# A change to a kernel

A Trainium2 kernel in Tile for eight cores. Each change is traced through the code before it is run; then its result is given, and at the end why.

## The inputs

From the reference program:

~~~python
D_MODEL = 2048
BATCH = 1
SEQ = 512
DEPTH = 1
CHUNK = 64
MEM_LEN = 256
H_A = 16
HKV_A = 2
G_A = H_A // HKV_A
HD_A = 64
WINDOW = 128
W_CH = WINDOW // CHUNK
H_B = 16
HD_B = 64
QBLK = 128
H_C = 4
HD_C = 256
NUM_BUCKETS = 32
MAX_DISTANCE = 128
A_Q = H_A * HD_A
A_KV = HKV_A * HD_A
B_W = H_B * HD_B
C_W = H_C * HD_C
N_BRANCH = 3
BRANCH_W = 1024
LN_EPS = 1e-5
SPLIT_SIZES = (A_Q, A_KV, A_KV, A_Q,
               B_W, B_W, B_W, H_B, B_W,
               C_W, C_W,
               N_BRANCH * D_MODEL)
N_IN = sum(SPLIT_SIZES)
kernel_name = "hybrid_swa_sink_fox_memxattn_deepnorm"
_drawn_inputs = setup_float32
def setup_float32(seed: int = 0) -> dict:
    key = jax.random.key(0)
    ks = jax.random.split(key, 16)
    beta = (8.0 * DEPTH) ** -0.25
    f32 = jnp.float32
    x = jax.random.normal(ks[0], (BATCH, SEQ, D_MODEL), f32)
    mem = jax.random.normal(ks[1], (BATCH, MEM_LEN, D_MODEL), f32)
    ln_in_g = 1.0 + 0.02 * jax.random.normal(ks[2], (D_MODEL,), f32)
    ln_in_b = 0.02 * jax.random.normal(ks[3], (D_MODEL,), f32)
    rel_table = 0.5 * jax.random.normal(ks[4], (NUM_BUCKETS, H_A), f32)
    col_scale = jnp.concatenate([
        jnp.ones((A_Q + A_KV,), f32), jnp.full((A_KV,), beta, f32), jnp.ones((A_Q + 2 * B_W,), f32),
        jnp.full((B_W,), beta, f32), jnp.ones((H_B + B_W + 2 * C_W + N_BRANCH * D_MODEL,), f32)])
    w_in = jax.random.normal(ks[5], (DEPTH, D_MODEL, N_IN), f32) * (D_MODEL ** -0.5) * col_scale
    b_gate = 0.02 * jax.random.normal(ks[6], (DEPTH, N_BRANCH, D_MODEL), f32)
    b_forget = jnp.linspace(1.0, 6.0, H_B, dtype=f32)[None, :] + 0.1 * jax.random.normal(ks[7], (DEPTH, H_B), f32)
    sinks = 0.5 * jax.random.normal(ks[8], (DEPTH, H_A), f32)
    mkv_scale = jnp.concatenate([jnp.ones((C_W,), f32), jnp.full((C_W,), beta, f32)])
    w_mem_kv = jax.random.normal(ks[9], (DEPTH, D_MODEL, 2 * C_W), f32) * (D_MODEL ** -0.5) * mkv_scale
    w_branch = jax.random.normal(ks[10], (DEPTH, N_BRANCH, BRANCH_W, D_MODEL), f32) * (BRANCH_W ** -0.5) * beta
    w_out = jax.random.normal(ks[11], (DEPTH, D_MODEL, D_MODEL), f32) * (D_MODEL ** -0.5) * beta
    ln_g = 1.0 + 0.02 * jax.random.normal(ks[12], (DEPTH, D_MODEL), f32)
    ln_b = 0.02 * jax.random.normal(ks[13], (DEPTH, D_MODEL), f32)
    return {"x": x, "mem": mem, "ln_in_g": ln_in_g, "ln_in_b": ln_in_b, "rel_table": rel_table,
            "w_in": w_in, "b_gate": b_gate, "b_forget": b_forget, "sinks": sinks,
            "w_mem_kv": w_mem_kv, "w_branch": w_branch, "w_out": w_out, "ln_g": ln_g, "ln_b": ln_b}
def setup_float32(seed=0):
    import zlib
    import numpy as np
    out = dict(_drawn_inputs(seed))
    spreads = {}
    factors = {'mem': 8.0,
     'ln_in_g': 2.772,
     'ln_in_b': 2.939,
     'rel_table': 8.0,
     'b_gate': 8.0,
     'b_forget': 147.072,
     'sinks': 200.0,
     'w_mem_kv': 8.0,
     'ln_g': 24.551,
     'ln_b': 23.453}
    for name, (base, spread) in spreads.items():
        noise = np.random.default_rng([zlib.crc32(name.encode()), seed]).standard_normal(out[name].shape)
        drawn = base * np.exp(spread * noise) if base else spread * noise
        out[name] = __import__('jax').numpy.asarray(drawn.astype(out[name].dtype))
    for name, factor in factors.items():
        out[name] = (out[name] * factor).astype(out[name].dtype)
    return out
def setup_inputs():
    return {k: jnp.asarray(v).astype(jnp.bfloat16) for k, v in setup_float32(0).items()}
~~~

## The kernel

This version passes the check below.

~~~python
import numpy as np
from concourse import mybir
import concourse.bass as bass
from concourse.libnrt import PhysicalAddress
from concourse.replica_groups import get_dma_mask_from_physical, logical_to_physical_core_id
BF = mybir.dt.bfloat16
F16 = mybir.dt.float16
F32 = mybir.dt.float32
ACT = mybir.ActivationFunctionType
ALU = mybir.AluOpType
AX = mybir.AxisListType
GROUPS = [list(range(8))]
AQ, AK, AV, AG = 0, 1024, 1152, 1280
BQ, BK, BV, BFO, BG = 2304, 3328, 4352, 5376, 5392
CQ, CG, MG = 6416, 7440, 8464
EPS = 1e-5
NEG = -1e30
ALPHA = 2.0 ** 0.25
_HALF = [15] * 37 + [14] * 27 + [13] * 18 + [12] * 14 + [11] * 9 + [10] * 7 + [9] * 4 + [8] * 4
_BUCKETS = _HALF + [7, 6, 5, 4, 3, 2, 1, 0] + [17, 18, 19, 20, 21, 22, 23] + [24] * 4 + [25] * 4 + [26] * 7 + [27] * 9 + [28] * 14 + [29] * 18
def input_shard_spec():
    return {"x": (None, ("core_a", "core_b", "hbm"), None)}
def _consts():
    p = np.arange(128)
    ident = np.eye(128, dtype=np.float32)
    same64 = (p[:, None] % 64 == p[None, :] % 64).astype(np.float32) * 0.5
    same32 = (p[:, None] % 32 == p[None, :] % 32).astype(np.float32) * 0.25
    sgn = np.zeros((128, 8), np.float32)
    sgn[:, 0] = np.where(p < 64, 1.0, -1.0)
    sgn[:, 1] = np.where(p // 32 < 2, 1.0, -1.0)
    sgn[:, 2] = np.where(p // 32 % 2 == 0, 1.0, -1.0)
    sgn[:, 3] = sgn[:, 1] * sgn[:, 2]
    selg = [
        ((p[:, None] // 64 == 0) & (p[:, None] % 64 == 32 * g + p[None, :] % 32)).astype(np.float32)
        for g in (0, 1)
    ]
    cmask = np.where(p[None, :] > p[:, None], NEG, 0.0).astype(np.float32)
    tri = (p[:, None] <= np.arange(512)[None, :]).astype(np.float32)
    oneh = np.zeros((128, 192), np.float32)
    for d, b in enumerate(_BUCKETS):
        oneh[b, d] = 1.0
    epsr = np.zeros((128, 8), np.float32)
    epsr[:, 1] = EPS
    early = np.concatenate([ident, same64, sgn, epsr], 1)
    late = np.concatenate([cmask, tri, oneh, selg[0], selg[1], same32], 1)
    return early.astype(np.float32), late.astype(np.float32)
KO = [j + 8 * h + 2 * i for i in range(4) for h in range(2) for j in range(2)]
def _slot(k):
    j = k % 8
    return j // 2, 2 * (j % 2) + k // 8
def _route(logical, node, rank):
    src = logical_to_physical_core_id(logical, node)
    dst = logical_to_physical_core_id(logical - logical % 8 + rank, node)
    pa = PhysicalAddress.from_phys(dst, node_id=node)
    return pa, get_dma_mask_from_physical(src, dst)
class _InOrder:
    def __init__(self, tc, eng):
        self._tc, self._eng = tc, eng
    def __getattr__(self, name):
        f = getattr(self._eng, name)
        def call(*a, **k):
            r = f(*a, **k)
            if r is not None and hasattr(r, "ins"):
                self._tc.keep_in_program_order(r)
            return r
        return call
def kernel(tc, ins, outs):
    nc = tc.nc
    assert len(_BUCKETS) == 191
    out = outs[0]
    w = ins["w_in"][0].rearrange("(k p) c -> p k c", p=128)
    wm = ins["w_mem_kv"][0].rearrange("(k p) c -> p k c", p=128)
    wb = ins["w_branch"][0].rearrange("n (k p) c -> p n k c", p=128)
    wo = ins["w_out"][0].rearrange("(k p) c -> p k c", p=128)
    x = ins["x"][0]
    mem = ins["mem"][0]
    early_d = nc.inline_tensor(_consts()[0], name="early")
    late_d = nc.inline_tensor(_consts()[1], name="late")
    relv_d = nc.dram_tensor("relv", (2, 128, 192), F32)
    pe, ve, ac, po, sp = (_InOrder(tc, e) for e in (nc.tensor, nc.vector, nc.scalar, nc.gpsimd, nc.sync))
    import contextlib
    with contextlib.ExitStack() as es:
        cp = es.enter_context(tc.sbuf_pool(name="const", bufs=1))
        ep = es.enter_context(tc.sbuf_pool(name="ev", bufs=4))
        m2 = es.enter_context(tc.sbuf_pool(name="m2", bufs=12))
        m1 = es.enter_context(tc.sbuf_pool(name="m1", bufs=18))
        wp = es.enter_context(tc.sbuf_pool(name="wts", bufs=20))
        pacc = es.enter_context(tc.psum_pool(name="pacc", bufs=4))
        psc = es.enter_context(tc.psum_pool(name="psc", bufs=2))
        ptr = es.enter_context(tc.psum_pool(name="ptr", bufs=2))
        def acc(cols=512):
            return pacc.tile([128, cols], F32, tag="acc", name="acc")
        def big(shape, dt, name):
            return m2.tile(shape, dt, tag="t", name=name)
        def mid(shape, dt, name):
            return m1.tile(shape, dt, tag="t", name=name)
        def small(shape, name, dt=F32):
            return cp.tile(shape, dt, name=name)
        xt = big([128, 1024], BF, "xt")
        xsrc = x[:, :].rearrange("t (h c) -> h t c", h=2)
        for h in range(2):
            (sp if h == 0 else ac).dma_start(out=xt[64 * h:64 * h + 64, :], in_=xsrc[h])
        early = cp.tile([128, 272], F32, name="early_s")
        sp.dma_start(out=early[:], in_=early_d[:, :])
        vecs = cp.tile([32, 128], BF, name="vecs")
        ac.dma_start(out=vecs[0:16, :], in_=ins["ln_in_g"].rearrange("(k p) -> k p", p=128))
        ac.dma_start(out=vecs[16:32, :], in_=ins["ln_in_b"].rearrange("(k p) -> k p", p=128))
        pid = nc.sync.partition_id()
        pidv = nc.vector.partition_id()
        bgv = cp.tile([6, 128], BF, name="bgv")
        def wload(src, off, name):
            t = wp.tile([128, 16, 128], BF, tag="w", name=name)
            sp.dma_start(out=t[:], in_=src[:, :, bass.ds(off, 128)])
            return lambda k: t[:, k, :]
        def wload256(src, off, name):
            ts = []
            for i in range(2):
                t = wp.tile([128, 8, 256], BF, tag="w", name=f"{name}{i}")
                sp.dma_start(out=t[:], in_=src[:, 8 * i:8 * i + 8, bass.ds(off, 256)])
                ts.append(t)
            return lambda k, c: ts[k // 8][:, k % 8, c]
        hd_c = pid // 2
        wbk = wload(w, pid * 128 + BK, "wbk")
        t1cols = [(BG, 128, 0), (AG, 128, 128), (BV, 128, 256), (BFO, 2, 384)]
        wt1 = [None] * 4
        for i in (0, 2, 1, 3):
            wt1[i] = wp.tile([128, 4, 386], BF, tag="w", name=f"wt1{i}")
        def t1_load(i, cols):
            for off, wd, o in cols:
                sp.dma_start(out=wt1[i][:, :, o:o + wd], in_=w[:, 4 * i:4 * i + 4, bass.ds(pid * wd + off, wd)])
        with nc.allow_non_contiguous_dma(reason="two forget columns"):
            t1_load(0, t1cols)
        def gate_loads(src, dst):
            ve.tensor_copy(dst, src)
        identf = early[:, 0:128]
        mhalf = small([128, 1], "mhalf")
        ve.memset(mhalf[:], -0.5)
        akT = cp.tile([128, 576], BF, name="akT")
        ve.memset(akT[:, 0:64], 0.0)
        avs = cp.tile([128, 8, 64], BF, name="avs")
        ve.memset(avs[0:64, 0, :], 0.0)
        sgn = early[:, 256:264]
        epsr = early[:, 264:272]
        def rstats(bn, sel, sg, name):
            ns = sg.shape[1] + 1
            st = small([128, 1 + ns], name + "st")
            ve.bn_aggr(out=st[:, 0:2], in_=bn[:])
            ve.tensor_scalar(out=st[:, 2:], in0=sg, scalar1=st[:, 0:1], scalar2=None, op0=ALU.mult)
            ps = psc.tile([128, 1 + ns], F32, tag="s", name=name + "ps")
            pe.matmul(ps[:], sel, st[:], start=True, stop=True, skip_group_check=True)
            mr = small([128, 1 + ns], name + "mr")
            ve.tensor_tensor(out=mr[:], in0=ps[:], in1=epsr[:, 0:1 + ns], op=ALU.add)
            va = small([128, 1], name + "va")
            if ns == 2:
                ve.scalar_tensor_tensor(out=va[:], in0=mr[:, 2:3], scalar=mr[:, 2:3], in1=mr[:, 1:2], op0=ALU.mult, op1=ALU.add)
            else:
                ve.tensor_tensor(out=mr[:, 2:], in0=mr[:, 2:], in1=mr[:, 2:], op=ALU.mult)
                ve.tensor_reduce(out=va[:], in_=mr[:, 1:], op=ALU.add, axis=AX.X)
            r = small([128, 1], name + "rs")
            po.tensor_tensor(out=r[:], in0=va[:], in1=mhalf[:], op=ALU.pow)
            return mr[:, 0:1], r
        lxbn = small([128, 2, 6], "lxbn")
        for i in range(2):
            ve.bn_stats(out=lxbn[:, i, :], in_=xt[:, i * 512:(i + 1) * 512])
        xmean, xr = rstats(lxbn, early[:, 128:256], sgn[:, 0:1], "lx")
        identb = cp.tile([128, 128], BF, name="identb")
        ve.tensor_copy(identb[:], identf)
        identh = cp.tile([128, 128], F16, name="identh")
        ve.tensor_copy(identh[:], identf)
        pv = ptr.tile([128, 32], BF, tag="t", name="pv")
        pe.transpose(pv[:], vecs[:], identb[0:32, 0:32])
        gb = cp.tile([128, 32], F32, name="gb")
        ac.copy(gb[:], pv[:])
        xn = big([128, 1024], F16, "xn")
        hT = [cp.tile([128, 4, 8, 64], F16, name=f"hT{i}") for i in range(4)]
        hown = [cp.tile([128, 4, 64], F16, name=f"hsb{i}") for i in range(4)]
        pxt = [psc.tile([128, 4, 2, 64], F16, tag="s", name="pxt") for i in range(2)]
        for i in range(4):
            ve.tensor_scalar(out=xn[:, i * 256:(i + 1) * 256], in0=xt[:, i * 256:(i + 1) * 256], scalar1=xmean, scalar2=xr[:], op0=ALU.subtract, op1=ALU.mult)
        for j in range(8):
            pe.transpose(pxt[j // 4][:, j % 4].rearrange("p a b -> p (a b)"), xn[:, j * 128:(j + 1) * 128], identh[:])
        for i in range(4):
            for n, (j, h) in enumerate(((2 * i, 0), (2 * i, 1), (2 * i + 1, 0), (2 * i + 1, 1))):
                k = j + 8 * h
                dst, src = hown[i][:, _slot(k)[1], :], pxt[j // 4][:, j % 4, h, :]
                if n == 3 or (n == 1 and i % 2 == 1):
                    ac.activation(dst, src, ACT.Identity, scale=gb[:, k:k + 1], bias=gb[:, 16 + k:17 + k])
                else:
                    ve.tensor_scalar(out=dst, in0=src, scalar1=gb[:, k:k + 1], scalar2=gb[:, 16 + k:17 + k], op0=ALU.mult, op1=ALU.add)
        with tc.collective(replica_groups=GROUPS, shared_outs=[t[:] for t in hT], sems=4) as cc:
            incs = [cc.remote_dma_broadcast_einops(hT[i][:], hown[i][:], remote_sem=cc.sems[i], repeat="R p k f -> S p k R f") for i in range(4)]
            for i in range(4):
                cc.wait_inc(cc.sems[i], incs[i], acquire=[hT[i][:]])
        gate_loads(hown[3][0:1, 0, 0:1], wt1[2][0:1, 0, 0:1])
        with nc.allow_non_contiguous_dma(reason="two forget columns"):
            for i in (2, 1, 3):
                t1_load(i, t1cols)
        wbq = wload(w, pid * 128 + BQ, "wbq")
        bfg = cp.tile([128, 2], BF, name="bfg")
        sp.dma_start(out=bfg[:], in_=ins["b_forget"][0:1, bass.ds(pid * 2, 2)].to_broadcast([128, 2]))
        late = wp.tile([128, 640], F32, tag="w", name="late_s")
        sp.dma_start(out=late[:], in_=late_d[:, 0:640])
        wakv = wload256(w, AK, "wakv")
        waq = wload(w, pid * 128 + AQ, "waq")
        late2 = cp.tile([128, 576], F32, name="late2_s")
        sp.dma_start(out=late2[:], in_=late_d[:, 640:1216])
        snk = cp.tile([128, 2], BF, name="snk")
        sp.dma_start(out=snk[:], in_=ins["sinks"][0:1, bass.ds(pid * 2, 2)].to_broadcast([128, 2]))
        relt = cp.tile([32, 2], BF, name="relt")
        with nc.allow_non_contiguous_dma(reason="two table columns"):
            sp.dma_start(out=relt[:], in_=ins["rel_table"][:, bass.ds(pid * 2, 2)])
        for n in range(3):
            sp.dma_start(out=bgv[2 * n:2 * n + 2, :],
                         in_=ins["b_gate"][0, n:n + 1, bass.ds(pid * 256, 256)].rearrange("o (a p) -> (o a) p", p=128))
        memn = wp.tile([128, 2048], BF, tag="w", name="memn")
        sp.dma_start(out=memn[:], in_=mem[bass.ds((pid % 2) * 128, 128), :])
        wmk = wload256(wm, hd_c * 256, "wmk")
        wmv = wload256(wm, hd_c * 256 + 1024, "wmv")
        rows = {}
        def load_row(nm, src):
            t = cp.tile([128, 512], BF, name=nm)
            for q in range(4):
                sp.dma_start(out=t[32 * q:32 * q + 32, :], in_=src[q * 512:(q + 1) * 512].unsqueeze(0).to_broadcast([32, 512]))
            rows[nm] = t
        def evac(dst, scale=None):
            def f(ps):
                if scale is None:
                    ac.copy(dst, ps[:])
                else:
                    ac.mul(dst, ps[:], scale)
            return f
        def group(ps_ap, lhs, rhs, ks, ps=None, done=None):
            for k in ks:
                pe.matmul(ps_ap, lhs(k), rhs(k), start=k == KO[0], stop=k == KO[15], skip_group_check=True)
                yield 1
            if done:
                done(ps)
        def run(g):
            for _ in g:
                pass
        mkv = cp.tile([128, 512], F16, name="mkv")
        def hmov(k):
            i, sl = _slot(k)
            return hT[i][:, sl, :, :].rearrange("p r f -> p (r f)")
        def hsta(k, t):
            i, sl = _slot(k)
            return hT[i][:, sl, 2 * t:2 * t + 2, :].rearrange("p r f -> p (r f)")
        def ctype(lhs, done):
            ps = acc()
            yield from group(ps[:], lhs, hmov, KO, ps, done)
        bkT = mid([128, 512], BF, "bkT")
        run(ctype(wbk, evac(bkT[:])))
        gate_ab = big([128, 4, 256], BF, "gate_ab")
        bv = cp.tile([128, 4, 128], BF, name="bv")
        zt = small([128, 4, 2], "zt")
        pst = [acc(386) for _ in range(4)]
        for i in (0, 2, 1, 3):
            for t in range(4):
                run(group(pst[t][:], lambda k: hsta(k, t), lambda k: wt1[i][:, k % 4, :], range(4 * i, 4 * i + 4)))
        zmin = small([128, 8], "zmin")
        zf = zt[:].rearrange("p t h -> p (t h)")
        for t in range(4):
            ve.tensor_tensor(out=zt[:, t, :], in0=pst[t][:, 384:386], in1=bfg[:], op=ALU.add)
            th = mid([128, 256], F32, "th")
            ac.activation(th[:], pst[t][:, 0:256], ACT.Tanh, scale=0.5)
            if t == 3:
                ve.tensor_scalar(out=zmin[:], in0=zf, scalar1=-1.0, scalar2=None, op0=ALU.mult)
                ve.tensor_tensor(out=zmin[:], in0=zmin[:], in1=zf, op=ALU.min)
            ve.scalar_tensor_tensor(out=gate_ab[:, t, :], in0=th[:], scalar=1.0, in1=pst[t][:, 0:256], op0=ALU.add, op1=ALU.mult)
            ve.tensor_copy(bv[:, t, :], pst[t][:, 256:384])
        ez = small([128, 8], "ez")
        ac.activation(ez[:], zmin[:], ACT.Exp)
        lz = small([128, 8], "lz")
        ac.activation(lz[:], ez[:], ACT.Ln, bias=1.0)
        nl = small([128, 8], "nl")
        ve.tensor_scalar(out=nl[:], in0=zf, scalar1=0.0, scalar2=-1.0, op0=ALU.min, op1=ALU.mult)
        ve.tensor_tensor(out=nl[:], in0=nl[:], in1=lz[:], op=ALU.add)
        nlh = small([128, 8], "nlh", F16)
        ve.tensor_copy(nlh[:], nl[:])
        cmask = cp.tile([128, 128], BF, name="cmask")
        po.tensor_copy(cmask[:], late[:, 0:128])
        tri = cp.tile([128, 512], F16, name="tri")
        po.tensor_copy(tri[:], late[:, 128:640])
        onehb = cp.tile([32, 192], BF, name="onehb")
        po.tensor_copy(onehb[:], late2[0:32, 0:192])
        snkf = small([128, 2], "snkf")
        po.tensor_copy(snkf[:], snk[:])
        bgate = small([128, 6], "bgate")
        selg = [late2[:, 192:320], late2[:, 320:448]]
        selq = late2[:, 448:576]
        bqT = mid([128, 512], BF, "bqT")
        run(ctype(wbq, evac(bqT[:], 0.125)))
        wcq = wload256(w, hd_c * 256 + CQ, "wcq")
        wcg = wload256(w, hd_c * 256 + CG, "wcg")
        hTca = ep.tile([128, 4, 4, 256], F16, tag="e", name="hTc")
        hTc = [hTca[:, i] for i in range(4)]
        aqT = mid([128, 512], BF, "aqT")
        mk = cp.tile([128, 2, 2, 128], F16, name="mk")
        mv = cp.tile([128, 2, 256], F16, name="mv")
        cqT = cp.tile([128, 2, 256], F16, name="cqT")
        gate_c = cp.tile([128, 2, 256], BF, name="gate_c")
        thg = cp.tile([128, 6, 512], F16, name="thg")
        def akv():
            ps = acc(256)
            for j in range(8):
                for i in range(2):
                    k = KO[8 * i + j]
                    pe.matmul(ps[64 * i:64 * i + 64, :], hown[_slot(k)[0]][:, _slot(k)[1], :], wakv(k, slice(0, 256)), start=j == 0, stop=j == 7,
                              tile_position=(0, 64 * i), skip_group_check=True)
                yield 0.5
            hi = mid([64, 256], F32, "akhi")
            ac.copy(hi[:], ps[64:128, :])
            mine = mid([64, 256], BF, "akmine")
            ve.tensor_tensor(out=mine[:], in0=ps[0:64, :], in1=hi[:], op=ALU.add)
            every = cp.tile([64, 8, 256], BF, name="akve")
            with tc.collective(replica_groups=GROUPS, shared_outs=[every[:]], sems=1) as cc:
                (recv,) = cc.sems
                inc = cc.remote_dma_broadcast_einops(every[:], mine[:], remote_sem=recv, repeat="R p f -> S p R f")
                cc.wait_inc(recv, inc, acquire=[every[:]])
            akve.append(every)
        akve = []
        def akv_pick():
            kv = (pidv // 4) * 64
            akd = big([64, 8, 2, 64], BF, "akd")
            for d in range(2):
                ve.tensor_copy(akd[:, :, d, :], akve[0][:, :, bass.ds(kv, 64)])
            ve.tensor_copy(avs[64:128, :, :], akve[0][:, :, bass.ds(kv + 128, 64)])
            ve.tensor_copy(avs[0:64, 1:8, :], akve[0][:, 0:7, bass.ds(kv + 128, 64)])
            return akd
        def ak_transposes(akd):
            pt = ptr.tile([128, 8, 64], BF, tag="t", name="ptAK")
            for c in range(8):
                pe.transpose(pt[:, c, :], akd[:, c].rearrange("p a b -> p (a b)"), identb[0:64, 0:64])
            ve.tensor_copy(akT[:, 64:576], pt[:].rearrange("p a b -> p (a b)"))
        memT = wp.tile([128, 16, 128], BF, tag="w", name="memT")
        def mem_gen():
            for gg in range(2):
                pm = ptr.tile([128, 8, 128], BF, tag="t", name="pm")
                for j in range(8):
                    k = gg * 8 + j
                    pe.transpose(pm[:, j, :], memn[:, k * 128:(k + 1) * 128], identb[:])
                    yield 0.25
                ac.copy(memT[:, gg * 8:gg * 8 + 8, :], pm[:])
        def mk_gen(t):
            ps = acc(128)
            for k in KO:
                pe.matmul(ps[:], wmk(k, ts[t]), memT[:, k, :], start=k == KO[0], stop=k == KO[15], skip_group_check=True)
                yield 0.25
            ac.copy(mkv[:, t * 128:(t + 1) * 128], ps[:])
        def mv_gen():
            ps = acc(256)
            for k in KO:
                pe.matmul(ps[:], memT[:, k, :], wmv(k, slice(0, 256)), start=k == KO[0], stop=k == KO[15], skip_group_check=True)
                yield 0.5
            ac.copy(mkv[:, 256:512], ps[:])
            every = ep.tile([128, 8, 512], F16, tag="e", name="mkve")
            with tc.collective(replica_groups=GROUPS, shared_outs=[every[:]], sems=1) as cc:
                (recv,) = cc.sems
                inc = cc.remote_dma_broadcast_einops(every[:], mkv[:], remote_sem=recv, repeat="R p f -> S p R f")
                cc.wait_inc(recv, inc, acquire=[every[:]])
            mkve.append(every)
        mkve = []
        def mkv_pick():
            two = mkve[0][:, bass.ds((pidv // 2) * 2, 2), :]
            ve.tensor_copy(mk[:].rearrange("p d r t -> p r d t"), two[:, :, 0:256].rearrange("p r (d t) -> p r d t", d=2))
            ve.tensor_copy(mv[:], two[:, :, 256:512])
        def half(lhs, rhs, done):
            ps = acc(256)
            for k in KO:
                pe.matmul(ps[:], lhs(k), rhs(k), start=k == KO[0], stop=k == KO[15], skip_group_check=True)
                yield 0.5
            done(ps)
        def cgate_done(t):
            def f(ps):
                th = mid([128, 256], F32, "thc")
                ac.activation(th[:], ps[:], ACT.Tanh, scale=0.5)
                ve.scalar_tensor_tensor(out=gate_c[:, t, :], in0=th[:], scalar=1.0, in1=ps[:], op0=ALU.add, op1=ALU.mult)
            return f
        def mg_done(i):
            return lambda ps: ac.activation(thg[:, i, :], ps[:], ACT.Tanh, scale=0.5, bias=bgate[:, i:i + 1])
        wmg = {}
        def mg_gen(i):
            n, dt = i // 2, i % 2
            yield from ctype(lambda k: wmg[n](k, slice(dt * 128, dt * 128 + 128)), mg_done(i))
        ts = [slice(0, 128), slice(128, 256)]
        work = [
            ("akv", akv),
            ("aq", lambda: ctype(waq, evac(aqT[:], 0.125))),
            ("mv", mem_gen),
            ("mv", lambda: mk_gen(0)),
            ("mv", lambda: mk_gen(1)),
            ("mv", mv_gen),
        ]
        for t in range(2):
            work.append(("cq", lambda t=t: half(lambda k: wcq(k, ts[t]), lambda k: hTc[_slot(k)[0]][:, _slot(k)[1], :], evac(cqT[:, t, :], 0.0625))))
        for t in range(2):
            work.append(("cg", lambda t=t: half(lambda k: hTc[_slot(k)[0]][:, _slot(k)[1], ts[t]], lambda k: wcg(k, slice(0, 256)), cgate_done(t))))
        for i in (2, 3, 0, 1, 4, 5):
            work.append(("mg", lambda i=i: mg_gen(i)))
        cur = [None, None]
        def fill(n):
            while n > 0:
                if cur[0] is None:
                    if not work:
                        return
                    cur[1], make = work.pop(0)
                    cur[0] = make()
                try:
                    n -= next(cur[0])
                except StopIteration:
                    cur[0] = None
        def need(name):
            while (cur[0] is not None and cur[1] == name) or any(w_[0] == name for w_ in work):
                fill(0.5)
        fill(4)
        adds, addm = [], []
        for h in range(2):
            ps = psc.tile([128, 512], F32, tag="s", name="cumps")
            for s in range(4):
                c = 2 * s + h
                pe.matmul(ps[:, s * 128:512], nlh[:, c:c + 1].to_broadcast([128, 128]), tri[:, 0:512 - s * 128],
                          start=s == 0, stop=s == 3, skip_group_check=True)
            a = big([128, 512], F32, f"adds{h}")
            ac.copy(a[:], ps[:])
            adds.append(a)
            d = big([128, 4, 128], F32, f"addm{h}")
            ve.tensor_tensor(out=d[:], in0=ps[:].rearrange("p (a b) -> p a b", a=4), in1=cmask[:].unsqueeze(1).to_broadcast([128, 4, 128]), op=ALU.add)
            addm.append(d)
        for i in range(4):
            ve.tensor_copy(hTc[i], hT[i][:].rearrange("p k r f -> p k (r f)")[:, :, bass.ds((pidv % 2) * 256, 256)])
        pb_ = ptr.tile([128, 6], BF, tag="t", name="pbg")
        pe.transpose(pb_[:], bgv[:], identb[0:6, 0:6])
        ve.tensor_scalar(out=bgate[:], in0=pb_[:], scalar1=0.5, scalar2=None, op0=ALU.mult)
        for h in range(2):
            ps = psc.tile([128, 192], F32, tag="s", name="relps")
            pe.matmul(ps[:], relt[:, h:h + 1].to_broadcast([32, 128]), onehb[:], start=True, stop=True)
            rv = mid([128, 192], F32, "relv")
            ac.copy(rv[:], ps[:])
            sp.dma_start(out=relv_d[h], in_=rv[:])
        bias0 = []
        for h in range(2):
            flat = relv_d[h].rearrange("p c -> (p c)")
            sk = flat[63:63 + 64 * 191].rearrange("(i c) -> i c", c=191)[:, 0:128]
            b0 = cp.tile([128, 128], F32, name=f"bias0{h}")
            sp.dma_start(out=b0[0:64, :], in_=sk)
            sp.dma_start(out=b0[64:128, :], in_=sk)
            bias0.append(b0)
        for n in (1, 0):
            wmg[n] = wload256(w, pid * 256 + (MG + n * 2048), f"wmg{n}")
        load_row("lig", ins["ln_in_g"])
        load_row("lib", ins["ln_in_b"])
        xqs = []
        for g in range(2):
            xq = mid([128, 512], BF, f"xq{g}")
            for q in range(4):
                sp.dma_start(out=xq[32 * q:32 * q + 32, :], in_=x[32 * g:32 * g + 32, q * 512:(q + 1) * 512])
            xqs.append(xq)
        wmg[2] = wload256(w, pid * 256 + (MG + 2 * 2048), "wmg2")
        load_row("lg", ins["ln_g"][0])
        load_row("lb", ins["ln_b"][0])
        wbr = []
        for n in (1, 0, 2):
            t = wp.tile([128, 8, 256], BF, tag="w", name=f"wbr{n}")
            sp.dma_start(out=t[:], in_=wb[:, n, :, bass.ds(pid * 256, 256)])
            wbr.append(t)
        wbr = [wbr[1], wbr[0], wbr[2]]
        nmax = small([128, 4, 2], "nmax")
        rsum = small([128, 4, 2], "rsum")
        rec = small([128, 4, 2], "rec")
        PB = []
        nm2 = small([128, 4, 2, 2], "nm2")
        for qt in range(4):
            n = (qt + 1) * 128
            pss, sms = [], []
            for h in range(2):
                hs_ = slice(h * 64, h * 64 + 64)
                ps = psc.tile([128, 512], F32, tag="s", name="sB")
                pe.matmul(ps[:, 0:n], bqT[hs_, qt * 128:(qt + 1) * 128], bkT[hs_, 0:n], start=True, stop=True, skip_group_check=True)
                pss.append(ps)
            for h in range(2):
                sm = big([128, 512], F32, f"sm{h}")
                if qt:
                    ve.tensor_tensor_reduce(out=sm[:, 0:n - 128], in0=pss[h][:, 0:n - 128], in1=adds[h][:, 0:n - 128], scale=-1.0, scalar=1e38,
                                            op0=ALU.add, op1=ALU.min, accum_out=nm2[:, qt, h, 0:1])
                ve.tensor_tensor_reduce(out=sm[:, n - 128:n], in0=pss[h][:, n - 128:n], in1=addm[h][:, qt, :], scale=-1.0, scalar=1e38,
                                        op0=ALU.add, op1=ALU.min, accum_out=nm2[:, qt, h, 1:2] if qt else nmax[:, qt, h:h + 1])
                sms.append(sm)
            if qt:
                ve.tensor_tensor(out=nmax[:, qt, :], in0=nm2[:, qt, :, 0], in1=nm2[:, qt, :, 1], op=ALU.min)
            for h in range(2):
                pb = mid([128, 512], BF, f"pb{qt}{h}")
                ac.activation(pb[:, 0:n], sms[h][:, 0:n], ACT.Exp, scale=-1.0, bias=nmax[:, qt, h:h + 1], accum_out=rsum[:, qt, h:h + 1])
                PB.append(pb)
            fill(5)
        oB = psc.tile([128, 4, 2, 64], F32, tag="s", name="oB")
        PTB = {}
        def b_transpose(qt):
            nb = qt + 1
            pt = ptr.tile([128, 2, nb, 128], BF, tag="t", name="ptB")
            for h in range(2):
                for kt in range(nb):
                    pe.transpose(pt[:, h, kt, :], PB[2 * qt + h][:, kt * 128:(kt + 1) * 128], identb[:])
            ptb = big([128, 2, nb, 128], BF, f"ptb{qt}")
            if qt % 2 == 0:
                ve.tensor_copy(ptb[:], pt[:])
            else:
                ac.copy(ptb[:], pt[:])
            PTB[qt] = ptb
        def b_pv(qt):
            for h in range(2):
                for kt in range(qt + 1):
                    pe.matmul(oB[:, qt, h, :], PTB[qt][:, h, kt, :], bv[:, kt, h * 64:h * 64 + 64], start=kt == 0, stop=kt == qt, skip_group_check=True)
        b_transpose(0)
        b_transpose(1)
        fill(2)
        b_pv(0)
        b_transpose(2)
        fill(2)
        b_pv(1)
        b_transpose(3)
        fill(2)
        b_pv(2)
        fill(2)
        b_pv(3)
        ve.tensor_scalar(out=rsum[:], in0=rsum[:], scalar1=2.0, scalar2=None, op0=ALU.mult)
        ve.reciprocal(rec[:], rsum[:])
        tmpB = big([128, 8, 64], F32, "tmpB")
        gB = mid([128, 4, 128], BF, "gB")
        ve.tensor_tensor(out=tmpB[:], in0=oB[:].rearrange("p a b c -> p (a b) c"),
                         in1=rec[:].rearrange("p a b -> p (a b)").unsqueeze(2).to_broadcast([128, 8, 64]), op=ALU.mult)
        ve.tensor_tensor(out=gB[:], in0=tmpB[:].rearrange("p (a b) c -> p a (b c)", a=4), in1=gate_ab[:, :, 0:128], op=ALU.mult)
        fill(9)
        mines = []
        def gather(src_blocks, name):
            pt = ptr.tile([128, 4, 128], BF, tag="t", name=name + "pt")
            for i, b in enumerate(src_blocks):
                pe.transpose(pt[:, i, :], b, identb[:])
            mine = mid([128, 512], BF, name + "m")
            ve.tensor_copy(mine[:], pt[:].rearrange("p a b -> p (a b)"))
            mines.append(mine)
            every = ep.tile([128, 8, 512], BF, tag="e", name=name + "e")
            with tc.collective(replica_groups=GROUPS, shared_outs=[every[:]], sems=1) as cc:
                (recv,) = cc.sems
                inc = cc.remote_dma_broadcast_einops(every[:], mine[:], remote_sem=recv, repeat="R p f -> S p R f")
                cc.wait_inc(recv, inc, acquire=[every[:]])
            return every
        eB = gather([gB[:, t, :] for t in range(4)], "eB")
        need("akv")
        akd = akv_pick()
        fill(5)
        ak_transposes(akd)
        need("aq")
        fill(3)
        amx = small([128, 2, 4], "amx")
        asum = small([128, 2, 4], "asum")
        pa = big([128, 2, 4, 128], BF, "pa")
        sa = [big([128, 4, 128], F32, f"sa{h}") for h in range(2)]
        for h in range(2):
            hs_ = slice(h * 64, h * 64 + 64)
            ps = psc.tile([128, 4, 128], F32, tag="s", name="sA")
            for t in range(4):
                for e in range(2):
                    c = 2 * t + e
                    pe.matmul(ps[e * 64:e * 64 + 64, t, :], aqT[hs_, c * 64:c * 64 + 64], akT[hs_, c * 64:c * 64 + 128], start=True, stop=True, skip_group_check=True)
            ve.tensor_tensor(out=sa[h][:], in0=ps[:], in1=bias0[h][:].unsqueeze(1).to_broadcast([128, 4, 128]), op=ALU.add)
            ve.memset(sa[h][0:64, 0, 0:64], NEG)
            ve.tensor_reduce(out=amx[:, h, :], in_=sa[h][:], op=ALU.max, axis=AX.X)
        snkb = snkf[:].unsqueeze(2).to_broadcast([128, 2, 4])
        ve.tensor_tensor(out=amx[:], in0=amx[:], in1=snkb, op=ALU.max)
        sd = small([128, 2, 4], "sd")
        ve.tensor_tensor(out=sd[:], in0=snkb, in1=amx[:], op=ALU.subtract)
        ve.tensor_scalar(out=amx[:], in0=amx[:], scalar1=-1.0, scalar2=None, op0=ALU.mult)
        es_ = small([128, 2, 4], "es_")
        ac.activation(es_[:], sd[:], ACT.Exp)
        for h in range(2):
            for t in range(4):
                ac.activation(pa[:, h, t, :], sa[h][:, t, :], ACT.Exp, bias=amx[:, h, t:t + 1], accum_out=asum[:, h, t:t + 1])
        fill(26)
        pt = ptr.tile([128, 8, 128], BF, tag="t", name="ptA")
        for h in range(2):
            for t in range(4):
                pe.transpose(pt[:, h * 4 + t, :], pa[:, h, t, :], identb[:])
        pta = big([128, 8, 128], BF, "pta")
        ac.copy(pta[:], pt[:])
        fill(5)
        oA = psc.tile([128, 4, 2, 64], F32, tag="s", name="oA")
        for t in range(4):
            for h in range(2):
                for e in range(2):
                    pe.matmul(oA[e * 64:e * 64 + 64, t, h, :], pta[:, h * 4 + t, e * 64:e * 64 + 64], avs[:, 2 * t + e, :], start=True, stop=True, skip_group_check=True)
        arec = small([128, 4, 2], "arec")
        ve.tensor_tensor(out=asum[:], in0=asum[:], in1=es_[:], op=ALU.add)
        ve.tensor_scalar(out=asum[:], in0=asum[:], scalar1=2.0, scalar2=None, op0=ALU.mult)
        ve.reciprocal(arec[:].rearrange("p t h -> p h t"), asum[:])
        tmpA = big([128, 8, 64], F32, "tmpA")
        gA = mid([128, 4, 128], BF, "gA")
        ve.tensor_tensor(out=tmpA[:], in0=oA[:].rearrange("p a b c -> p (a b) c"),
                         in1=arec[:].rearrange("p a b -> p (a b)").unsqueeze(2).to_broadcast([128, 8, 64]), op=ALU.mult)
        ve.tensor_tensor(out=gA[:], in0=tmpA[:].rearrange("p (a b) c -> p a (b c)", a=4), in1=gate_ab[:, :, 128:256], op=ALU.mult)
        fill(10)
        eA = gather([gA[:, t, :] for t in range(4)], "eA")
        need("cq")
        mkv_pick()
        fill(3)
        cmx = small([128, 2], "cmx")
        csum = small([128, 2], "csum")
        pc = mid([128, 2, 256], BF, "pc")
        ps = psc.tile([128, 2, 256], F32, tag="s", name="sC")
        for t in range(2):
            for d in range(2):
                pe.matmul(ps[:, t, :], cqT[:, d, t * 128:(t + 1) * 128], mk[:, d].rearrange("p r t -> p (r t)"), start=d == 0, stop=d == 1, skip_group_check=True)
        ve.tensor_reduce(out=cmx[:], in_=ps[:], op=ALU.max, axis=AX.X)
        ve.tensor_scalar(out=cmx[:], in0=cmx[:], scalar1=-1.0, scalar2=None, op0=ALU.mult)
        for t in range(2):
            ac.activation(pc[:, t, :], ps[:, t, :], ACT.Exp, bias=cmx[:, t:t + 1], accum_out=csum[:, t:t + 1])
        fill(8)
        pt = ptr.tile([128, 2, 2, 128], BF, tag="t", name="ptC")
        for t in range(2):
            for d in range(2):
                pe.transpose(pt[:, t, d, :], pc[:, t, d * 128:(d + 1) * 128], identb[:])
        ptc = mid([128, 2, 2, 128], BF, "ptc")
        ve.tensor_copy(ptc[:], pt[:])
        need("cg")
        fill(3)
        oC = psc.tile([128, 2, 256], F32, tag="s", name="oC")
        for t in range(2):
            for d in range(2):
                pe.matmul(oC[:, t, :], ptc[:, t, d, :], mv[:, d, :], start=d == 0, stop=d == 1, skip_group_check=True)
        crec = small([128, 2], "crec")
        ve.tensor_scalar(out=csum[:], in0=csum[:], scalar1=2.0, scalar2=None, op0=ALU.mult)
        ve.reciprocal(crec[:], csum[:])
        gC = mid([128, 2, 256], BF, "gC")
        for t in range(2):
            ve.scalar_tensor_tensor(out=gC[:, t, :], in0=oC[:, t, :], scalar=crec[:, t:t + 1], in1=gate_c[:, t, :], op0=ALU.mult, op1=ALU.mult)
        fill(6)
        eC = gather([gC[:, t, d * 128:(d + 1) * 128] for d in range(2) for t in range(2)], "eC")
        wout = []
        for k in range(16):
            t = wp.tile([128, 2048], BF, tag="w", name=f"wout{k}")
            if k == 0:
                gate_loads(mines[-1][0:1, 0:1], t[0:1, 0:1])
            sp.dma_start(out=t[:], in_=wo[:, k, :])
            wout.append(t)
        fill(10)
        mrx = small([128, 2], "mrx")
        ve.tensor_copy(mrx[:, 0:1], xmean)
        ve.tensor_copy(mrx[:, 1:2], xr[:])
        hres = []
        for g in range(2):
            ps = psc.tile([128, 2], F32, tag="s", name="selps")
            pe.matmul(ps[:], selg[g], mrx[:], start=True, stop=True)
            mr = small([128, 2], f"mrg{g}")
            ve.tensor_copy(mr[:], ps[:])
            hr = big([128, 512], F32, f"hres{g}")
            ve.tensor_scalar(out=hr[:], in0=xqs[g][:], scalar1=mr[:, 0:1], scalar2=mr[:, 1:2], op0=ALU.subtract, op1=ALU.mult)
            ve.scalar_tensor_tensor(out=hr[:], in0=hr[:], scalar=ALPHA, in1=rows["lig"][:], op0=ALU.mult, op1=ALU.mult)
            ve.scalar_tensor_tensor(out=hr[:], in0=rows["lib"][:], scalar=ALPHA, in1=hr[:], op0=ALU.mult, op1=ALU.add)
            hres.append(hr)
        need("mg")
        mall = []
        for g in range(2):
            gs = slice(32 * g, 32 * g + 32)
            mine = mid([128, 8, 2, 32], BF, f"mm{g}")
            for dt in range(2):
                ds_ = slice(dt * 128, dt * 128 + 128)
                terms = []
                for n, e in ((1, eB), (0, eA), (2, eC)):
                    ps = acc(256)
                    for k in range(8):
                        if n == 2:
                            c, hd = k // 2, k % 2
                            rhs = e[:, 2 * c:2 * c + 2, hd * 256:(hd + 1) * 256].rearrange("p r (a b) -> p r a b", b=64)[:, :, :, gs]
                        else:
                            rhs = e[:, k, :].rearrange("p (a b) -> p a b", b=64)[:, :, gs]
                        pe.matmul(ps[:], wbr[n][:, k, ds_], rhs, start=k == 0, stop=k == 7)
                    tm = mid([128, 8, 32], F32, f"term{n}")
                    ve.scalar_tensor_tensor(out=tm[:], in0=thg[:, 2 * n + dt, :].rearrange("p (a b) -> p a b", b=64)[:, :, gs], scalar=1.0,
                                            in1=ps[:].rearrange("p (a b) -> p a b", b=32), op0=ALU.add, op1=ALU.mult)
                    terms.append(tm)
                    if n == 0:
                        ve.tensor_tensor(out=terms[0][:], in0=terms[0][:], in1=terms[1][:], op=ALU.add)
                ve.tensor_tensor(out=mine[:, :, dt, :], in0=terms[0][:], in1=terms[2][:], op=ALU.add)
            ma = mid([128, 8, 64], BF, f"mall{g}")
            with tc.collective(replica_groups=GROUPS, shared_outs=[ma[:]], sems=1) as cc:
                (recv,) = cc.sems
                inc = cc.remote_dma_broadcast_einops(ma[:], mine[:].rearrange("p s d f -> p s (d f)"), remote_sem=recv, rearrange="R p S f -> S p R f")
                cc.wait_inc(recv, inc, acquire=[ma[:]])
            mall.append(ma)
        accs = []
        evs = []
        for g in range(2):
            ev = ep.tile([128, 8, 512], BF, tag="e", name=f"ev{g}")
            nc.gpsimd.memset(ev[:], 0.0)
            evs.append(ev)
        def out_mm(g, ks, cols):
            for k in ks:
                R, dt = k // 2, k % 2
                for q in range(4):
                    pe.matmul(accs[g][cols.start // 256][32 * q:32 * q + 32, 0:cols.stop - cols.start], mall[g][:, R, dt * 32:dt * 32 + 32], wout[k][:, q * 512 + cols.start:q * 512 + cols.stop],
                              start=k == 0, stop=k == 15, tile_position=(0, 32 * q), skip_group_check=True)
        def out_y(g, y, bn, i, cols):
            ve.scalar_tensor_tensor(out=y[:, cols], in0=accs[g][cols.start // 256][:, 0:cols.stop - cols.start], scalar=0.5, in1=hres[g][:, cols], op0=ALU.mult, op1=ALU.add)
            ve.bn_stats(out=bn[:, i, :], in_=y[:, cols])
        ys = [big([128, 512], F32, f"y{g}") for g in range(2)]
        bns = [small([128, 1, 6], "lybn0"), small([128, 2, 6], "lybn1")]
        accs.append([acc()])
        out_mm(0, range(16), slice(0, 512))
        out_y(0, ys[0], bns[0], 0, slice(0, 512))
        accs.append([acc(256), acc(256)])
        out_mm(1, range(16), slice(0, 256))
        cc = es.enter_context(tc.collective(replica_groups=GROUPS, shared_outs=[evs[0][:], evs[1][:]], sems=2))
        for g in range(2):
            y = ys[g]
            if g == 1:
                out_y(1, y, bns[1], 0, slice(0, 256))
                out_mm(1, range(16), slice(256, 512))
                out_y(1, y, bns[1], 1, slice(256, 512))
            ym, yr = rstats(bns[g], selq, sgn[:, 1:4], f"ly{g}")
            ve.scalar_tensor_tensor(out=y[:], in0=y[:], scalar=ym, in1=rows["lg"][:], op0=ALU.subtract, op1=ALU.mult)
            yo = mid([128, 512], BF, f"yo{g}")
            ve.scalar_tensor_tensor(out=yo[:], in0=y[:], scalar=yr[:], in1=rows["lb"][:], op0=ALU.mult, op1=ALU.add)
            ev = evs[g]
            for arm in tc.SwitchCoreId([mybir.EngineType.Pool]):
                me = arm.logical % 8
                to, mask = _route(arm.logical, arm.node_id_4, 0)
                cc.remote_dma(ev[:, me, :], yo[:], remote_sem=cc.sems[g], dma_engine_mask=mask, pid=to.pnc, routing_id=to.rid)
                if me == 0:
                    total = sum(bin(_route(arm.logical + r, arm.node_id_4, 0)[1]).count("1") for r in range(8))
                    cc.wait_inc(cc.sems[g], total, acquire=[ev[:]])
            ov = out[0].rearrange("(r a t) (q c) -> a q t r c", r=8, a=2, q=4)
            for q in range(4):
                sp.dma_start(out=ov[g, q], in_=ev[32 * q:32 * q + 32, :, :])
~~~

## The check

Each version is built for the chip and then run in the instruction-level simulator with its race detector on. The run must end, and the outputs must be finite and agree with the reference within bounds. A version can fail by a data race, a semaphore race, a deadlock, NaN or inf, wrong values, a read of memory that it has not written, or a refusal by the build. The simulator fills memory that was never written with NaN and refuses most reads of bytes that still belong to an earlier tile. Tile gives a tile its slot at its first write; tiles of one tag take their slots in the order in which the code first writes them, while other ready work may be reordered; a deadlock over slots is found when the kernel is built.

## Change 1, to the kernel above

~~~diff
--- before.py
+++ after.py
@@ -81,10 +81,10 @@
     import contextlib
     with contextlib.ExitStack() as es:
         cp = es.enter_context(tc.sbuf_pool(name="const", bufs=1))
-        ep = es.enter_context(tc.sbuf_pool(name="ev", bufs=4))
+        ep = es.enter_context(tc.sbuf_pool(name="ev", bufs=5))
         m2 = es.enter_context(tc.sbuf_pool(name="m2", bufs=12))
         m1 = es.enter_context(tc.sbuf_pool(name="m1", bufs=18))
-        wp = es.enter_context(tc.sbuf_pool(name="wts", bufs=20))
+        wp = es.enter_context(tc.sbuf_pool(name="wts", bufs=18))
         pacc = es.enter_context(tc.psum_pool(name="pacc", bufs=4))
         psc = es.enter_context(tc.psum_pool(name="psc", bufs=2))
         ptr = es.enter_context(tc.psum_pool(name="ptr", bufs=2))
@@ -200,6 +200,9 @@
         sp.dma_start(out=bfg[:], in_=ins["b_forget"][0:1, bass.ds(pid * 2, 2)].to_broadcast([128, 2]))
         late = wp.tile([128, 640], F32, tag="w", name="late_s")
         sp.dma_start(out=late[:], in_=late_d[:, 0:640])
+        memn = wp.tile([128, 2048], BF, tag="w", name="memn")
+        sp.dma_start(out=memn[:], in_=mem[bass.ds((pid % 2) * 128, 128), :])
+        wmk = wload256(wm, hd_c * 256, "wmk")
         wakv = wload256(w, AK, "wakv")
         waq = wload(w, pid * 128 + AQ, "waq")
         late2 = cp.tile([128, 576], F32, name="late2_s")
@@ -212,9 +215,6 @@
         for n in range(3):
             sp.dma_start(out=bgv[2 * n:2 * n + 2, :],
                          in_=ins["b_gate"][0, n:n + 1, bass.ds(pid * 256, 256)].rearrange("o (a p) -> (o a) p", p=128))
-        memn = wp.tile([128, 2048], BF, tag="w", name="memn")
-        sp.dma_start(out=memn[:], in_=mem[bass.ds((pid % 2) * 128, 128), :])
-        wmk = wload256(wm, hd_c * 256, "wmk")
         wmv = wload256(wm, hd_c * 256 + 1024, "wmv")
         rows = {}
         def load_row(nm, src):
@@ -250,6 +250,10 @@
             yield from group(ps[:], lhs, hmov, KO, ps, done)
         bkT = mid([128, 512], BF, "bkT")
         run(ctype(wbk, evac(bkT[:])))
+        hTca = ep.tile([128, 4, 4, 256], F16, tag="e", name="hTc")
+        hTc = [hTca[:, i] for i in range(4)]
+        for i in range(4):
+            ve.tensor_copy(hTc[i], hT[i][:].rearrange("p k r f -> p k (r f)")[:, :, bass.ds((pidv % 2) * 256, 256)])
         gate_ab = big([128, 4, 256], BF, "gate_ab")
         bv = cp.tile([128, 4, 128], BF, name="bv")
         zt = small([128, 4, 2], "zt")
@@ -292,8 +296,6 @@
         run(ctype(wbq, evac(bqT[:], 0.125)))
         wcq = wload256(w, hd_c * 256 + CQ, "wcq")
         wcg = wload256(w, hd_c * 256 + CG, "wcg")
-        hTca = ep.tile([128, 4, 4, 256], F16, tag="e", name="hTc")
-        hTc = [hTca[:, i] for i in range(4)]
         aqT = mid([128, 512], BF, "aqT")
         mk = cp.tile([128, 2, 2, 128], F16, name="mk")
         mv = cp.tile([128, 2, 256], F16, name="mv")
@@ -384,11 +386,11 @@
             yield from ctype(lambda k: wmg[n](k, slice(dt * 128, dt * 128 + 128)), mg_done(i))
         ts = [slice(0, 128), slice(128, 256)]
         work = [
+            ("mk", mem_gen),
+            ("mk", lambda: mk_gen(0)),
+            ("mk", lambda: mk_gen(1)),
             ("akv", akv),
             ("aq", lambda: ctype(waq, evac(aqT[:], 0.125))),
-            ("mv", mem_gen),
-            ("mv", lambda: mk_gen(0)),
-            ("mv", lambda: mk_gen(1)),
             ("mv", mv_gen),
         ]
         for t in range(2):
@@ -412,7 +414,7 @@
         def need(name):
             while (cur[0] is not None and cur[1] == name) or any(w_[0] == name for w_ in work):
                 fill(0.5)
-        fill(4)
+        fill(6)
         adds, addm = [], []
         for h in range(2):
             ps = psc.tile([128, 512], F32, tag="s", name="cumps")
@@ -426,8 +428,6 @@
             d = big([128, 4, 128], F32, f"addm{h}")
             ve.tensor_tensor(out=d[:], in0=ps[:].rearrange("p (a b) -> p a b", a=4), in1=cmask[:].unsqueeze(1).to_broadcast([128, 4, 128]), op=ALU.add)
             addm.append(d)
-        for i in range(4):
-            ve.tensor_copy(hTc[i], hT[i][:].rearrange("p k r f -> p k (r f)")[:, :, bass.ds((pidv % 2) * 256, 256)])
         pb_ = ptr.tile([128, 6], BF, tag="t", name="pbg")
         pe.transpose(pb_[:], bgv[:], identb[0:6, 0:6])
         ve.tensor_scalar(out=bgate[:], in0=pb_[:], scalar1=0.5, scalar2=None, op0=ALU.mult)
@@ -656,6 +656,11 @@
             ve.scalar_tensor_tensor(out=hr[:], in0=hr[:], scalar=ALPHA, in1=rows["lig"][:], op0=ALU.mult, op1=ALU.mult)
             ve.scalar_tensor_tensor(out=hr[:], in0=rows["lib"][:], scalar=ALPHA, in1=hr[:], op0=ALU.mult, op1=ALU.add)
             hres.append(hr)
+        evs = []
+        for g in range(2):
+            ev = ep.tile([128, 8, 512], BF, tag="e", name=f"ev{g}")
+            ve.memset(ev[:, 1:8, :], 0.0)
+            evs.append(ev)
         need("mg")
         mall = []
         for g in range(2):
@@ -687,11 +692,6 @@
                 cc.wait_inc(recv, inc, acquire=[ma[:]])
             mall.append(ma)
         accs = []
-        evs = []
-        for g in range(2):
-            ev = ep.tile([128, 8, 512], BF, tag="e", name=f"ev{g}")
-            nc.gpsimd.memset(ev[:], 0.0)
-            evs.append(ev)
         def out_mm(g, ks, cols):
             for k in ks:
                 R, dt = k // 2, k % 2
@@ -708,7 +708,7 @@
         out_y(0, ys[0], bns[0], 0, slice(0, 512))
         accs.append([acc(256), acc(256)])
         out_mm(1, range(16), slice(0, 256))
-        cc = es.enter_context(tc.collective(replica_groups=GROUPS, shared_outs=[evs[0][:], evs[1][:]], sems=2))
+        cc = es.enter_context(tc.collective(replica_groups=GROUPS, shared_outs=[evs[0][:, 1:8, :], evs[1][:, 1:8, :]], sems=2))
         for g in range(2):
             y = ys[g]
             if g == 1:
@@ -717,16 +717,18 @@
                 out_y(1, y, bns[1], 1, slice(256, 512))
             ym, yr = rstats(bns[g], selq, sgn[:, 1:4], f"ly{g}")
             ve.scalar_tensor_tensor(out=y[:], in0=y[:], scalar=ym, in1=rows["lg"][:], op0=ALU.subtract, op1=ALU.mult)
-            yo = mid([128, 512], BF, f"yo{g}")
-            ve.scalar_tensor_tensor(out=yo[:], in0=y[:], scalar=yr[:], in1=rows["lb"][:], op0=ALU.mult, op1=ALU.add)
             ev = evs[g]
+            ve.scalar_tensor_tensor(out=ev[:, 0, :], in0=y[:], scalar=yr[:], in1=rows["lb"][:], op0=ALU.mult, op1=ALU.add)
             for arm in tc.SwitchCoreId([mybir.EngineType.Pool]):
                 me = arm.logical % 8
                 to, mask = _route(arm.logical, arm.node_id_4, 0)
-                cc.remote_dma(ev[:, me, :], yo[:], remote_sem=cc.sems[g], dma_engine_mask=mask, pid=to.pnc, routing_id=to.rid)
-                if me == 0:
-                    total = sum(bin(_route(arm.logical + r, arm.node_id_4, 0)[1]).count("1") for r in range(8))
-                    cc.wait_inc(cc.sems[g], total, acquire=[ev[:]])
+                if me:
+                    cc.remote_dma(ev[:, me, :], ev[:, 0, :], remote_sem=cc.sems[g], dma_engine_mask=mask, pid=to.pnc, routing_id=to.rid)
+                else:
+                    if g == 0:
+                        cc.wait_entry_barrier(synchronizes=[])
+                    total = sum(bin(_route(arm.logical + r, arm.node_id_4, 0)[1]).count("1") for r in range(1, 8))
+                    cc.wait_inc(cc.sems[g], total, acquire=[ev[:, 1:8, :]])
             ov = out[0].rearrange("(r a t) (q c) -> a q t r c", r=8, a=2, q=4)
             for q in range(4):
                 sp.dma_start(out=ov[g, q], in_=ev[32 * q:32 * q + 32, :, :])
~~~

### Trace

1. Diff in order.
 - Pools: `ev` goes 4→5 slots and `wts` 20→18.
 - `memn` and `wmk` loads move ahead of `wakv` (tag w).
 - The `hTca` allocation and its four copies move to just after `bkT`.
 - `work`: `mem_gen` and both `mk_gen` go first under the name "mk"; `fill(4)` becomes `fill(6)`.
 - `ev0` and `ev1` are allocated before `need("mg")` and cleared by `ve.memset(ev[:, 1:8, :])`; the Pool memsets go.
 - The last collective shares only blocks 1:8. `yo` is gone, and the result is written to `ev[:, 0, :]`.
 - Core 0 no longer sends. It calls `wait_entry_barrier` and counts ranks 1..7.

2. Space. An `ev` slot is 8·512·2 = 8192 B (`hTca` is 4·4·256·2 = 8192 B). A `wts` slot is 4096 B (`wout`, 2048·2). The change is +8192 − 2·4096 = 0 B. Two `yo` tiles only shared the m1 tag, whose size stays. No growth.

3. Can 18 `wts` slots deadlock? First writes in order: wbk 1, wt1 2-5, wbq 6, late 7, memn 8, wmk 9-10, wakv 11-12, waq 13, wmv 14-15, wcq 16-17, wcg 18-19, memT 20, wmg[1] 21-22, wmg[0] 23-24, wmg[2] 25-26, wbr 27-29, wout 30-45.
 - 19 needs one release: `wbk`, whose readers end in `run(ctype(wbk, ...))`.
 - 20 (`memT`, written by ACT) needs a second: the `pst` matmuls end wt1's use before it.
 - 26 needs eight: wbk, four wt1, wbq, late (Pool copies), memn (transposes inside `fill(6)`). All precede the loads.
 - 27-28 need `wmk`. `mem_gen` costs 16·0.25 = 4, each `mk_gen` 4, so "mk" ends at 12 units. `fill(6)` plus qt0's 5 gives 11, so it ends in qt1's fill.
 - 29 needs one of `wakv`; the akv matmuls end at unit 16, also reached in qt1.
 So SP blocks at the `wbr` loads until PE has passed qt1. Does PE need a later SP load there? It reads `bqT`, `bkT`, `wmk`, `memT`, `wakv` and `hown`, and VectorE reads `adds` and `addm`, all loaded or computed earlier. SP's next work after `wbr` is `wout`. No cycle.

4. `wout`: 16 tiles plus three live `wbr` is 19, above 18. So `wout15` cannot start until a `wbr` tile is released. The first release is `wbr[1]`, last read at g=1, dt=1, n=1 of the merge. Does the merge need `wout`? Its matmuls read `wbr[n]` and `eB/eA/eC`; `thg` comes from `wmg`. `out_mm` reads `wout[15]` only after the merge in PE order. SP has nothing between `wout15` and the output DMA. The build should find no cycle; it costs lateness only. `gate_loads` on VectorE writes `wout0`, when all of tiles 1-20 have had their last reader queued earlier, so that write is not stuck either.

5. The `ev` tag. Order: hTc 1, then `mkve` or `eB`. Work before `mkve`: 12 + 4 (akv) + 16 (aq) + 8 (mv) = 40 units. Fills before eB: 6 + 20 + 8 + 9 = 43, so `mkve` is second, eB 3, eA 4, eC 5, ev0 6, ev1 7. ev0 needs hTc released: by `need("cg")` its last reader is queued. ev1 needs `mkve` released: `mkv_pick()` is an earlier VectorE read. Both memsets are behind these in VectorE's program and depend on nothing ahead of them.

6. Early `hTc` copies. They read all four `hT[i]`, acquired by `cc.wait_inc(cc.sems[i], incs[i], acquire=[hT[i][:]])` earlier. `pidv` is set near the start. `wcq` and `wcg` are consumed later. Nothing rewrites hT.

7. Reordered work. `memn` is loaded by SP before the fill, `identb` exists, and `ts` is bound before any generator runs. A half-done `mk_gen(0)` holds one `acc` bank (8 of its 16 matmuls after 2 units) while `cumps` uses `psc`, a different bank, so its zero region does not touch the open group; the Trainium skill's PSUM page limits `first_mm` to its own 2 KiB bank. `pm` is 8·128·2 = 2048 B, one bank in `ptr`. akv's tail runs in qt2's fill; `akve[0]` is read after `need("akv")`. `aqT` finishes at unit 32 and its evacuation by 34, before `need("aq")`. `mkve[0]` is read after `need("cq")`. `bgate` is written before any mg item.

8. m1 order: bkT, four th, bqT, two relv, two xq, four pb, two pb (qt2), akhi, akmine: 18. pb30 and pb31 then reuse th slots whose readers finished long before. No new SP wait is formed by the two xq DMAs, numbers 9 and 10.

9. Output gather. Is every byte of `ev` that the output DMA reads written? Blocks 1..7 by `ve.memset`, block 0 by the `scalar_tensor_tensor` with bf16 output into SBUF, same shape [128, 512] as `yo`. On cores 1..7 nothing else lands; on core 0 blocks 1..7 are received. No unwritten read.
 - The send goes from local `ev[:, 0, :]` into core 0's `ev[:, me, :]`, me = 1..7, inside the shared slices. Core 0's own VectorE write to block 0 is disjoint from every incoming block.
 - Could a remote write meet core 0's memset, or an old hTc reader? The memsets precede the collective's entry, whose `shared_outs` name exactly those bytes.
 - Nothing writes block 0 after the send; the output DMA also only reads it.

10. Counts. Rank 0 formerly added its own mask's popcount. It sends nothing now, and `range(1, 8)` drops exactly that term. `r` gives `_route(arm.logical + r, ..., 0)`, the same call senders make. `cc.sems[0]` and `cc.sems[1]` each receive seven sends, once. Only the full total lets core 0 proceed, matching the DMA page's rule that only the full count means all data landed.

11. Entry barrier. Core 0 no longer issues a remote DMA, so a wait that came with one would be missing; `if g == 0: cc.wait_entry_barrier(synchronizes=[])` supplies one on Pool. Does g=1 lack it? The collective is the same, entered once. How the builder keeps the barrier's state across arms is not in the printed lines. An empty `synchronizes` seems harmless as core 0 writes to no peer.

12. Values on other cores. Block 0 of `out` on cores 1..7 now holds their own rows rather than zeros. The earlier code wrote zeros for blocks of other ranks there, so core 0 carries the result. Whether outputs of other cores are combined is not shown; core 0's own `out` is complete.

13. Weighing. The tightest place is `wout15` waiting on `wbr[1]`, closed by the merge not reading `wout`. The riskiest new access is the remote write into `ev[:, me, :]` after a VectorE clear, closed by `shared_outs=[evs[0][:, 1:8, :], evs[1][:, 1:8, :]]`. The leftover doubt is the explicit barrier wait. No fault follows from the printed lines; the forecast is a pass.

Verdict before the run: it passes the check (chance of passing: 81 in 100).

### Result

The version passed the check.

## Why change 1 passed

A near version read memory that it had not written, or went out of bounds:

~~~text
concourse.bass_interp.WorkerFailure: Worker process crashed during simulation: 3 (exit code 1), 4 (exit code 1), 5 (exit code 1), 6 (exit code 1), 7 (exit code 1), 8 (exit code 1)
Worker 3 raised RuntimeError: Attempt to read data for sbuf tensor ev0_1312 (id: 197) accessed memory that's potentially conflicting with
- hTc_283 (line 253, id: 51)
(The other workers' errors are in this exception's `raised`, and on stderr.)
~~~

From that version to this one:

~~~diff
--- before.py
+++ after.py
@@ -657,4 +657,9 @@
             ve.scalar_tensor_tensor(out=hr[:], in0=rows["lib"][:], scalar=ALPHA, in1=hr[:], op0=ALU.mult, op1=ALU.add)
             hres.append(hr)
+        evs = []
+        for g in range(2):
+            ev = ep.tile([128, 8, 512], BF, tag="e", name=f"ev{g}")
+            ve.memset(ev[:, 1:8, :], 0.0)
+            evs.append(ev)
         need("mg")
         mall = []
@@ -688,8 +693,4 @@
             mall.append(ma)
         accs = []
-        evs = []
-        for g in range(2):
-            ev = ep.tile([128, 8, 512], BF, tag="e", name=f"ev{g}")
-            evs.append(ev)
         def out_mm(g, ks, cols):
             for k in ks:
~~~

The likeliest break was on cores 1 to 7. `cc.remote_dma(ev[:, me, :], ev[:, 0, :], ...)` fills blocks only in core 0's `ev`, yet every core runs `sp.dma_start(out=ov[g, q], in_=ev[32 * q:32 * q + 32, :, :])` over all eight blocks. Elsewhere, block 0 comes from the `scalar_tensor_tensor`; blocks 1 to 7 come only from `ve.memset(ev[:, 1:8, :], 0.0)`.

The near version had no memset. With five slots in the `ev` tag, the first-write order is hTc, mkve, eB, eA, eC, ev0, so ev0 takes hTc's slot. Its message names this pair: a read of `ev0_1312` over `hTc_283`. The message names no instruction, but on cores 1 to 7 `ev0` has only two readers in the printed code: the send, which reads only the written block 0, and the output DMA, which reads all eight blocks. So the reader is the output DMA. The memset now makes those bytes ev0's own.

The rule, from the message and the stated check, is that for most reads, the output DMA's here included, a tile's bytes must be written under that tile before they are read.

The early memset also waits for nothing that comes later: the `cq` and `cg` work was issued before `ev0`, and `mkv_pick()` before `ev1`. The memset precedes the collective whose `shared_outs` name the same blocks, so a peer's write follows the clear. Core 0 omits its own send, and `range(1, 8)` omits its count.

On a chip. No chip run of this version is shown, and a pass in the simulator leaves that open.

The trace in hindsight. The forecast was right. Step 9 decided it: it asked whether every byte the output DMA reads is written, and named `ve.memset` for blocks 1 to 7. Step 5 supplied the slot order that the near version's message confirms for ev0 and hTc. The recounts hold: 45 `wts` tiles, 40 units before mkve against 43 of fill, 18 m1 tiles, and `wout15` waiting for the first `wbr`. Step 11 rested on builder behaviour that is not printed, and step 12 on how other cores' outputs are judged; the pass settles both for this check only.

To carry over. When a full clear of a receive buffer is narrowed or moved, check on the cores that receive nothing that each block the later DMA reads still has a local writer under that tile's name, especially where the tile reuses a slot.
